# A change to a kernel

A Trainium2 kernel in Tile for eight cores. Each change is traced through the code before it is run; then its result is given, and at the end why.

## The inputs

From the reference program:

~~~python
D_MODEL = 1024
BATCH = 1
SEQ = 512
DEPTH = 2
DEC_BATCH = 1
DEC_SEQ = 256
PAST_LEN = 128
GRID_W = 64
CHUNK = 128
A_WIDTH = D_MODEL // 2
A_GROUPS = 4
A_GROUP_DIM = A_WIDTH // A_GROUPS
NA_HEADS = 8
NA_HEAD_DIM = (D_MODEL - A_WIDTH) // NA_HEADS
NA_WIDTH = NA_HEADS * NA_HEAD_DIM
NA_KH_MAX = 8
NA_KW = 16
DIFF_HEADS = 8
DIFF_HEAD_DIM = D_MODEL // DIFF_HEADS // 2
DIFF_WIDTH = DIFF_HEADS * 2 * DIFF_HEAD_DIM
D_FF = 4 * D_MODEL
Q_BLOCK = 128
LN_EPS = 1e-5
DEEPNORM_ALPHA = (2 * DEPTH) ** 0.25
DEEPNORM_BETA = (8 * DEPTH) ** -0.25
kernel_name = "hybrid_gmlp_natten_diffattn_encoder"
_first_inputs = setup_float32
_narrow_inputs = setup_float32
~~~

The reference program's inputs, by name, type and shape, before any split over the cores:

~~~text
x_prompt: bfloat16 [1, 512, 1024]
x_sample: bfloat16 [1, 256, 1024]
l0_w_in: bfloat16 [1024, 2560]
l0_w_out: bfloat16 [1024, 1024]
l0_gate_ln_g: bfloat16 [512]
l0_gate_ln_b: bfloat16 [512]
l0_w_spatial: bfloat16 [4, 128, 128]
l0_b_spatial: bfloat16 [4, 128]
l0_na_rpb: bfloat16 [8, 15, 31]
l0_ln1_g: bfloat16 [1024]
l0_ln1_b: bfloat16 [1024]
l0_w_ff1: bfloat16 [1024, 4096]
l0_w_ff2: bfloat16 [4096, 1024]
l0_ln2_g: bfloat16 [1024]
l0_ln2_b: bfloat16 [1024]
l1_w_in: bfloat16 [1024, 3072]
l1_w_out: bfloat16 [1024, 1024]
l1_lambda_q1: bfloat16 [64]
l1_lambda_k1: bfloat16 [64]
l1_lambda_q2: bfloat16 [64]
l1_lambda_k2: bfloat16 [64]
l1_subln_g: bfloat16 [128]
l1_ln1_g: bfloat16 [1024]
l1_ln1_b: bfloat16 [1024]
l1_w_ff1: bfloat16 [1024, 4096]
l1_w_ff2: bfloat16 [4096, 1024]
l1_ln2_g: bfloat16 [1024]
l1_ln2_b: bfloat16 [1024]
~~~

## The kernel

This version passes the check below. Parts that the changes do not touch are left out, as marked.

~~~python
import math
import ml_dtypes
import numpy as np
from concourse import bass, mybir
from concourse.kernels.custom_comms.operand import DstId, remote_transfer
from concourse.libnrt import PhysicalAddress, get_dma_mask_from_physical, logical_to_physical_core_id
BF = mybir.dt.bfloat16
F32 = mybir.dt.float32
ACT = mybir.ActivationFunctionType
ALU = mybir.AluOpType
AX = mybir.AxisListType
ALPHA = 4 ** 0.25
LAM_INIT = 0.8 - 0.6 * math.exp(-0.3)
EPS = 1e-5
BIG = 3.0e38
NEG = -1.0e9
GROUP = [list(range(8))]
def input_shard_spec():
    eight = ("core_a", "core_b", "hbm")
    return {
        "l0_w_ff1": (None, "hbm"),
        "l0_w_ff2": ("hbm", None),
# ... lines 23 to 29 left out
    }
def send(tc, cc, sem, peers):
    for arm in tc.SwitchCoreId([mybir.EngineType.Pool], n=256):
        me = arm.logical % 8
        todo = peers(me)
        if not todo:
            continue
        per = 16 // len(todo)
        taken, transfers = 0, []
        for rank, dst, src in todo:
            to = arm.logical - me + rank
            phys = logical_to_physical_core_id(to % 128, arm.node_id_4, trn_type="TRN2")
            pa = PhysicalAddress.from_phys(phys)
            free = get_dma_mask_from_physical(arm.pa.phys, phys) & ~taken
            lanes = sum(1 << e for e in [e for e in range(16) if free >> e & 1][:per])
            taken |= lanes
            transfers.append(
                remote_transfer(
                    dst_ids=[DstId(rid=pa.rid, pnc=pa.pnc)],
                    dma_engine_mask=lanes,
                    remote_sem=sem.sem,
                    src=src,
                    dst=dst,
                )
            )
        cc.remote_dma_fused(transfers)
def lanes_of(me, peer):
    return bin(get_dma_mask_from_physical(
        logical_to_physical_core_id(me, 0, trn_type="TRN2"),
        logical_to_physical_core_id(peer, 0, trn_type="TRN2"),
    )).count("1")
def kernel(tc, ins, outs):
    nc = tc.nc
    with tc.sbuf_pool(name="sb", bufs=1) as sb, tc.psum_pool(name="ps", bufs=1) as ps, tc.tile_pool(
        name="dr", bufs=1, space=bass.MemoryType.DRAM
    ) as dr:
        body(tc, nc, sb, ps, dr, ins, outs)
def body(tc, nc, sb, ps, dr, ins, outs):
    E = mybir.EngineType
    with tc.manual_schedule(engines={E.PE, E.Activation, E.DVE, E.Pool, E.SP}):
        Kernel(tc, nc, sb, ps, dr, ins, outs).run()
def after(tc, later, earlier):
    tc.add_manual_dep(
        later.ins,
        earlier.ins.name,
        mybir.DependencyInfo(mybir.DependencyClass.Sync, mybir.DependencyReason.DATA),
        reason="load order",
    )
class Kernel:
    def __init__(self, tc, nc, sb, ps, dr, ins, outs):
        self.tc, self.nc, self.sb, self.ps, self.dr, self.ins, self.outs = tc, nc, sb, ps, dr, ins, outs
        self.pe, self.dve, self.act, self.pool, self.sp = nc.tensor, nc.vector, nc.scalar, nc.gpsimd, nc.sync
        self.bulk = []
    def T(self, shape, dt, name, tag=None, bufs=None):
        kw = {}
        if tag:
            kw["tag"] = tag
        if bufs:
            kw["bufs"] = bufs
        return self.sb.tile(shape, dt, name=name, **kw)
    def bank(self, shape, dt, name):
        return self.ps.tile(shape, dt, name=name, tag="bank", bufs=8)
    def sem(self):
        return self.sems.pop(0)
    def load_bulk(self, out, in_, gate=None, depth=3):
        d = self.sp.dma_start(out=out, in_=in_)
        if gate is not None:
            after(self.tc, d, gate)
        if len(self.bulk) >= depth:
            after(self.tc, d, self.bulk[-depth])
        self.bulk.append(d)
    def wout_chunks(self, l):
        w = self.T([128, 8, 1024], BF, f"wo{l}", tag="wo")
        src = self.ins[f"l{l}_w_out"]
        chunks = []
        for q in range(8):
            if l == 0:
                h, c = q // 4, q % 4
                chunks.append(
                    (
                        w[64 * h : 64 * h + 64, 2 * c : 2 * c + 2],
                        src[512 * h + 128 * c : 512 * h + 128 * c + 128].rearrange("(r p) f -> p r f", p=64),
                    )
                )
            else:
                chunks.append((w[:, q], src[128 * q : 128 * q + 128]))
        return w, chunks
    def w1_chunks(self, l):
        w1, chunks = [], []
        for q in range(8):
            t = self.T([128, 8, 256], BF, f"w1_{l}_{q}", tag=f"w1_{q}")
            for h in range(2):
                src = self.ins[f"l{l}_w_ff1"][512 * h : 512 * h + 512, 256 * q : 256 * q + 256]
                chunks.append((t[:, 4 * h : 4 * h + 4], src.rearrange("(k p) c -> p k c", p=128)))
            w1.append(t)
        return w1, chunks
    def w2_chunks(self, l):
        w2, chunks = [], []
        for q in range(4):
            t = self.T([128, 16, 256], BF, f"w2_{l}_{q}", tag=f"w2_{q}")
            for h in range(4):
                src = self.ins[f"l{l}_w_ff2"][512 * h : 512 * h + 512, 256 * q : 256 * q + 256]
                chunks.append((t[:, 4 * h : 4 * h + 4], src.rearrange("(k p) c -> p k c", p=128)))
            w2.append(t)
        return w2, chunks
    def load_all(self, chunks, gate=None):
        for out, in_ in chunks:
            self.load_bulk(out, in_, gate)
            gate = None
    def warm(self, n):
        pt = self.bank([128, 128], F32, "warm")
        for _ in range(n):
            self.pe.matmul(pt[:], self.ones[:], self.ones[:], start=True, stop=True)
    def stats_mm(self, ysq):
        stat = self.bank([128, 2, 48], F32, "op_stat")
        for m in range(8):
            self.pe.matmul(stat[:], self.ones[:], ysq[:, m], start=(m == 0), stop=(m == 7))
        return stat
    def layer_norm(self, ysq, stat, gain, bias, out):
        dve, act, T = self.dve, self.act, self.T
        mean = stat[:, 0, :]
        m2 = T([128, 48], F32, "ln_m2", bufs=2)
        act.activation(m2[:], mean, ACT.Square)
        d = T([128, 8, 48], BF, "ln_d", bufs=2)
        sl = [slice(0, 4), slice(4, 8)]
        wide = lambda a: a.unsqueeze(1).to_broadcast([128, 4, 48])
        var = T([128, 48], F32, "ln_var", bufs=2)
        dve.scalar_tensor_tensor(var[:], stat[:, 1, :], EPS, m2[:], op0=ALU.add, op1=ALU.subtract)
        lnv = T([128, 48], F32, "ln_lnv", bufs=2)
        act.activation(lnv[:], var[:], ACT.Ln)
        rstd = T([128, 48], BF, "ln_rstd", bufs=2)
        act.activation(rstd[:], lnv[:], ACT.Exp, scale=-0.5)
        for j in sl:
            dve.tensor_tensor(d[:, j], ysq[:, j, 0], wide(mean), op=ALU.subtract)
        for j in sl:
            dve.tensor_tensor(d[:, j], d[:, j], wide(rstd[:]), op=ALU.mult)
            dve.tensor_tensor(d[:, j], d[:, j], gain[:, j], op=ALU.mult)
            dve.tensor_tensor(out[:, j], d[:, j], bias[:, j], op=ALU.add)
    def square(self, ysq, q):
        sl = slice(4 * q, 4 * q + 4)
        if q:
            self.dve.tensor_tensor(ysq[:, sl, 1], ysq[:, sl, 0], ysq[:, sl, 0], op=ALU.mult)
        else:
            self.act.activation(ysq[:, sl, 1], ysq[:, sl, 0], ACT.Square)
    def spread(self, lnc, l):
        out = []
        for v in range(4):
            t = self.T([128, 8, 48], BF, f"ln_w{l}_{v}", tag=f"ln_w{v}")
            c = 32 * l + 8 * v
            self.pool.tensor_copy(t[:], lnc[:, c : c + 8].unsqueeze(2).to_broadcast([128, 8, 48]))
            out.append(t)
        return out
    def out_proj_ln(self, l, rc, wo, xres, cols):
        tc, cc, dve = self.tc, self.cc, self.dve
        def proj(h, q):
            pt = self.bank([128, 4, 48], F32, "op_ps")
            for m in range(4):
                mm = 4 * q + m
                for r in range(8):
                    self.pe.matmul(
                        pt[:, m], wo[:, r, 128 * mm : 128 * mm + 128], rc[:, r, 48 * h : 48 * h + 48], start=(r == 0), stop=(r == 7)
                    )
            return pt
        def evac(h, q, pt):
            sl = slice(4 * q, 4 * q + 4)
            dve.scalar_tensor_tensor(ysq[h][:, sl, 0], xres[h][:, sl], ALPHA, pt[:], op0=ALU.mult, op1=ALU.add)
            self.square(ysq[h], q)
        def norm(h, stat):
            xp = self.x1p[l][h]
            self.layer_norm(ysq[h], stat, cols[0], cols[1], xp[:, 0])
            s = self.sem()
            send(tc, cc, s, lambda me: [(me ^ 1, xp[:, 1], xp[:, 0])])
            cc.wait_inc(s, 16, acquire=[xp[:, 1]])
        ysq = [self.T([128, 8, 2, 48], BF, "op_ysq", bufs=2) for h in range(2)]
        p = proj(0, 0)
        evac(0, 0, p)
        evac(0, 1, proj(0, 1))
        p = proj(1, 0)
        stat = self.stats_mm(ysq[0])
        p1 = proj(1, 1)
        norm(0, stat)
        self.warm(14)
        def second():
            evac(1, 0, p)
            evac(1, 1, p1)
            norm(1, self.stats_mm(ysq[1]))
        return second
    def ffn(self, l, w1, w2, cols, dst, second, each, late, started=None, between=None):
        tc, cc, pe, act, dve, T = self.tc, self.cc, self.pe, self.act, self.dve, self.T
        hid = T([128, 16, 2, 2, 48], BF, f"h{l}", tag="h")
        def up(h, sides, q, n):
            xp = self.x1p[l][h]
            m = len(sides)
            pt = self.bank([128, n, m, 48], F32, "f1_ps")
            for k0 in (0, 4):
                for b in range(n):
                    bb = n * q + b
                    for k in range(k0, k0 + 4):
                        i = pe.matmul(
                            pt[:, b],
                            w1[bb // 2][:, k, 128 * (bb % 2) : 128 * (bb % 2) + 128],
                            xp[:, sides[0] : sides[0] + m, k, :],
                            start=(k == 0 and b == 0),
                            stop=(k == 7),
                            skip_group_check=True,
                        )
            return i, pt
        def act2(h, sides, q, n, pt):
            m = len(sides)
            r = T([128, n, m, 48], F32, "f1_r", bufs=3)
            act.activation(r[:], pt[:], ACT.Relu)
            dve.tensor_tensor(hid[:, n * q : n * q + n, sides[0] : sides[0] + m, h, :], r[:], r[:], op=ALU.mult)
        i, pt = up(0, (0,), 0, 8)
        second()
        if started:
            started(i)
        act2(0, (0,), 0, 8, pt)
        act2(0, (0,), 1, 8, up(0, (0,), 1, 8)[1])
        for q in range(2):
            act2(0, (1,), q, 8, up(0, (1,), q, 8)[1])
        for q in range(4):
            act2(1, (0, 1), q, 4, up(1, (0, 1), q, 4)[1])
        def down(q, side, h0, nh, late=16, pt=None, blocks=(0, 1, 2, 3)):
            if pt is None:
                pt = self.bank([128, 4, nh, 48], F32, "f2_ps")
            for k0, k1 in ((0, late), (late, 16)):
                for b in blocks:
                    w = w2[2 * q + b // 2]
                    for k in range(k0, k1):
                        pe.matmul(
                            pt[:, b],
                            w[:, k, 128 * (b % 2) : 128 * (b % 2) + 128],
                            hid[:, k, side, h0 : h0 + nh, :],
                            start=(k == 0 and b == 0),
                            stop=(k == 15),
                            skip_group_check=True,
                        )
            return pt
        def partner(q):
            pt = down(q, 1, 0, 2, 12)
            part = T([128, 4, 2, 48], BF, "f2_part", bufs=2)
            act.copy(part[:], pt[:])
            s = self.sem()
            rcv = self.prt[l][q]
            send(tc, cc, s, lambda me: [(me ^ 1, rcv[:], part[:])])
            cc.wait_inc(s, 16, acquire=[rcv[:]])
        def resid(h, q):
            t = T([128, 4, 48], F32, "f2_t", bufs=4)
            dve.scalar_tensor_tensor(
                t[:], self.x1p[l][h][:, 0, 4 * q : 4 * q + 4], ALPHA, self.prt[l][q][:, :, h, :], op0=ALU.mult, op1=ALU.add
            )
            return t
        def total(h, q, pt, t):
            sl = slice(4 * q, 4 * q + 4)
            dve.tensor_tensor(ysq[h][:, sl, 0], t[:], pt[:, :, 0, :], op=ALU.add)
            self.square(ysq[h], q)
        def norm(h, stat):
            self.layer_norm(ysq[h], stat, cols[2], cols[3], dst[h][:])
        if between:
            between()
        ysq = [T([128, 8, 2, 48], BF, "op_ysq", bufs=2) for h in range(2)]
        partner(0)
        partner(1)
        p0 = down(0, 0, 0, 1)
        t = [[None, None], [None, None]]
        t[0][0] = resid(0, 0)
        total(0, 0, p0, t[0][0])
        p1 = down(1, 0, 0, 1)
        for h, q in ((0, 1), (1, 0), (1, 1)):
            t[h][q] = resid(h, q)
        total(0, 1, p1, t[0][1])
        p0 = down(0, 0, 1, 1, blocks=(0, 1))
        stat = self.stats_mm(ysq[0])
        p0 = down(0, 0, 1, 1, pt=p0, blocks=(2, 3))
        p1 = down(1, 0, 1, 1)
        norm(0, stat)
        if not late:
            each(0)
        total(1, 0, p0, t[1][0])
        total(1, 1, p1, t[1][1])
        if late:
            each(0)
        stat = self.stats_mm(ysq[1])
        norm(1, stat)
        each(1)
    def turn(self, src_tok, seq):
        if seq == 0:
            self.mT = self.T([128, 8, 2, 48], BF, "mT", bufs=2)
        n, t0, f0, f = ((4, 0, 0, 32), (2, 4, 32, 16))[seq]
        pt = self.bank([128, n, 128], BF, "mt_ps")
        for i in range(n):
            self.pe.transpose(pt[:, i], src_tok[:, t0 + i], self.ident[:])
        src = pt[:].rearrange("p i x -> p (i x)").rearrange("p (s h f) -> p s h f", s=8, h=2)
        eng = self.act.copy if seq == 0 else self.dve.tensor_copy
        return eng(self.mT[:, :, :, f0 : f0 + f], src)
    def to_owner(self, rc):
        cc = self.cc
        s = self.sem()
        n = cc.remote_dma_broadcast_einops(
            rc[:], self.mT[:].rearrange("p s h f -> p s (h f)"), remote_sem=s, rearrange="R p S f -> S p R f"
        )
        cc.wait_inc(s, n, acquire=[rc[:]])
    def scores(self, lhsT, kT, c0, nk):
        pS = self.bank([128, 512], F32, "s_ps")
        self.pe.matmul(pS[:, 0:nk], lhsT, kT[:, c0 : c0 + nk], start=True, stop=True)
        return pS
    def biased(self, pS, nk, table):
        z = self.T([128, 512], F32, "z", tag="xn", bufs=6)
        nm = self.T([128, 1], F32, "nm", bufs=8)
        self.dve.tensor_tensor_reduce(
            z[:, 0:nk], pS[:, 0:nk], table, scale=1.0, scalar=BIG, op0=ALU.add, op1=ALU.min, accum_out=nm[:]
        )
        return z, nm
    def soft(self, znm, nk, tag, su):
        z, nm = znm
        P = self.T([128, 512], BF, "P" + tag, bufs=3)
        self.act.activation(P[:, 0:nk], z[:, 0:nk], ACT.Exp, scale=-1.0, bias=nm[:], accum_out=su)
        return P
    def run(self):
        tc, nc, ins, outs, T, bank = self.tc, self.nc, self.ins, self.outs, self.T, self.bank
        pe, dve, act, pool, sp = self.pe, self.dve, self.act, self.pool, self.sp
        st_all = T([128, 8, 12], F32, "st_all")
        rc0 = T([128, 8, 96], BF, "rc0")
        rc1 = T([128, 8, 96], BF, "rc1")
        self.x1p = x1p = [[T([128, 2, 8, 48], BF, f"x1p{l}_{h}") for h in range(2)] for l in range(2)]
        self.prt = prt = [[T([128, 4, 2, 48], BF, f"prt{l}_{q}") for q in range(2)] for l in range(2)]
        fin = T([128, 8, 1024], BF, "fin")
        xT1 = fin[:, 0:6, :].rearrange("p a b -> p (a b)").rearrange("p (h j r k t) -> p h j r k t", h=2, j=2, r=8, k=4)
        xn = []
        def load_x(i):
            t = T([128, 1024], BF, f"xn{i}", tag="xn", bufs=6)
            src = ins["x_prompt"][0, 128 * i : 128 * i + 128] if i < 4 else ins["x_sample"][0, 128 * (i - 4) : 128 * (i - 4) + 128]
            sp.dma_start(out=t[:], in_=src)
            xn.append(t)
        win0 = T([128, 8, 5, 64], BF, "win0", tag="h")
        self.ones = ones = T([128, 128], BF, "ones")
        dve.memset(ones[:], 1.0 / 1024.0)
# ... lines 367 to 372 left out
        rdram = self.dr.tile([1, 672], BF, name="rdram")
# ... lines 374 to 376 left out
        act.preload_act_table_set("gelu_apprx_tanh_and_others")
        pid = sp.partition_id()
        def load_win0(slot, j):
            sp.dma_start(
                out=win0[:, :, slot, :],
                in_=ins["l0_w_in"][:, bass.ds(pid * 64 + 512 * j, 64)].rearrange("(k p) c -> p k c", p=128),
            )
# ... lines 384 to 409 left out
        sp.dma_start(out=wsp[:], in_=ins["l0_w_spatial"][0])
        bsp = T([128, 1], BF, "bsp")
        sp.dma_start(out=bsp[:], in_=ins["l0_b_spatial"][0].unsqueeze(1))
        glg = T([128, 64], BF, "glg")
        sp.dma_start(out=glg[:], in_=ins["l0_gate_ln_g"][:].partition_broadcast(128))
        glb = T([128, 64], BF, "glb")
        sp.dma_start(out=glb[:], in_=ins["l0_gate_ln_b"][:].partition_broadcast(128))
        small = []
        lnr = T([64, 128], BF, "lnr")
# ... lines 419 to 422 left out
        lamv = []
        for nm in ("q1", "k1", "q2", "k2"):
            t = T([128, 64], BF, f"lam{nm}")
            small.append((t[:], ins[f"l1_lambda_{nm}"][:].partition_broadcast(128)))
# ... lines 427 to 431 left out
        small.append((slope[:], slope_d[bass.ds(pid, 1), :].broadcast_to([128, 1])))
        epst = T([128, 1], F32, "epst")
        pool.memset(epst[:], EPS)
        b40 = T([128, 1], F32, "b40")
        pool.memset(b40[:], -20.0 * math.log(2.0))
        q0 = T([128, 768], BF, "q0", tag="q0")
        k0 = T([128, 768], BF, "k0", tag="k0")
        cm = tc.collective(
            replica_groups=GROUP,
            shared_outs=[st_all[:], rc0[:], rc1[:], fin[:]] + [t[:] for l in prt for t in l] + [t[:] for l in x1p for t in l],
            sems=28,
        )
        with cm as cc:
            self.cc = cc
            self.sems = list(cc.sems)
            sem = self.sem
            xT = T([128, 8, 768], BF, "xT", tag="xT")
            vu = T([128, 6, 128], F32, "vu")
            V0 = T([128, 6, 64], BF, "V0")
            def flip(i):
                c = slice(128 * i, 128 * i + 128)
                for h in range(2):
                    pt = bank([128, 4, 128], BF, "xt_ps")
                    for k in range(4):
                        kk = 4 * h + k
                        pe.transpose(pt[:, k], xn[i][:, 128 * kk : 128 * kk + 128], ident[:])
                    if h == 0:
                        act.copy(xT[:, 0:4, c], pt[:])
                    else:
                        dve.tensor_copy(xT[:, 4:8, c], pt[:])
            def proj(p):
                pv = bank([128, 2, 192], F32, "v_ps")
                for i in range(2):
                    c = slice(256 * p + 128 * i, 256 * p + 128 * i + 128)
                    for k in range(8):
                        pe.matmul(pv[:, i], xT[:, k, c], win0[:, k, 0:3, :], start=(k == 0), stop=(k == 7))
                act.activation(vu[:, 2 * p : 2 * p + 2], pv[:, :, 0:128], ACT.Gelu_apprx_tanh)
                dve.tensor_copy(V0[:, 2 * p : 2 * p + 2], pv[:, :, 128:192])
            def qk(c0, n):
                half = n // 2
                pq = []
                for j in range(2):
                    p = bank([128, 256], F32, "qk_ps")
                    c = slice(c0 + half * j, c0 + half * j + half)
                    for k in range(8):
                        pe.matmul(p[:, 0:half], win0[:, k, 3:5, :], xT[:, k, c], start=(k == 0), stop=(k == 7))
                    pq.append((p, c))
                return pq
            def qk_copy(c0, n, pq):
                half = n // 2
                for j in range(2):
                    p, c = pq[j]
                    if j == 0:
                        act.activation(q0[0:64, c], p[0:64, 0:half], ACT.Copy, scale=-0.125)
                    dve.tensor_copy(k0[0:64, c], p[64:128, 0:half])
                    if j == 1:
                        act.activation(q0[0:64, c], p[0:64, 0:half], ACT.Copy, scale=-0.125)
            st = T([128, 2, 6], F32, "st")
            vsq = T([128, 6, 64], F32, "vsq", tag="gs")
            def gate_stats(a, b):
                dve.tensor_reduce(st[:, 0, a:b], vu[:, a:b, 0:64], axis=AX.X, op=ALU.add)
                dve.tensor_tensor(vsq[:, a:b], vu[:, a:b, 0:64], vu[:, a:b, 0:64], op=ALU.mult)
                dve.tensor_reduce(st[:, 1, a:b], vsq[:, a:b], axis=AX.X, op=ALU.add)
            def share_stats():
                sg_ = sem()
                n = cc.remote_dma_broadcast_einops(
                    st_all[:], st[:].rearrange("p a b -> p (a b)"), remote_sem=sg_, repeat="R p f -> S p R f"
                )
                cc.wait_inc(sg_, n, acquire=[st_all[:]])
            flip(0)
            flip(1)
# ... lines 503 to 530 left out
            def tile_of(i):
                seq = 0 if i < 4 else 1
                c0, nk, kt0 = (0, 512, 0) if seq == 0 else (512, 256, 4)
                return i - 4 * seq, c0, nk, kt0, nk // 128
            S, P, PT = {}, {}, {}
            def na_b(i):
                a, c0, nk, kt0, nb = tile_of(i)
                S[i] = bank([128, 512], F32, "s_ps")
                pe.matmul(S[i][:, 0:nk], revt[:], wrev[:, 7 - 2 * a : 7 - 2 * a + nk // 64], start=True, stop=False)
            def na_s(i):
                a, c0, nk, kt0, nb = tile_of(i)
                if i not in S:
                    na_b(i)
                pe.matmul(S[i][:, 0:nk], q0[0:64, 128 * i : 128 * i + 128], k0[0:64, c0 : c0 + nk], start=False, stop=True)
            def na_bias(i):
                a, c0, nk, kt0, nb = tile_of(i)
                nm = T([128, 1], F32, "nm", bufs=8)
                dve.tensor_reduce(nm[:], S[i][:, 0:nk], axis=AX.X, op=ALU.min)
                S[i] = S[i], nm
            def na_soft(i):
                a, c0, nk, kt0, nb = tile_of(i)
                P[i] = self.soft(S[i], nk, "a", su0[:, i : i + 1])
# ... lines 553 to 556 left out
            def gate_pre():
                pool.tensor_copy(bsf[:], bsp[:])
                b2 = T([128, 64], F32, "g_b2")
                pool.tensor_scalar(b2[:], glb[:], rows[:], bsf[:], op0=ALU.mult, op1=ALU.add)
                u = vu[:, :, 64:128]
                pool.tensor_tensor(ub[:], u, b2[:].unsqueeze(1).to_broadcast([128, 6, 64]), op=ALU.mult)
                pool.tensor_tensor(up[:], u, glg[:].unsqueeze(1).to_broadcast([128, 6, 64]), op=ALU.mult)
# ... lines 564 to 579 left out
            def gate_mix():
                pm = bank([128, 6, 64], F32, "mix_ps")
                pe.matmul(pm[:], wsT[:], vl[:], start=True, stop=True)
                dve.tensor_tensor(up[:], up[:], pm[:], op=ALU.mult)
                dve.tensor_tensor(mtok[:, :, 0:64], up[:], ub[:], op=ALU.add)
            def na_flip1(i):
                a, c0, nk, kt0, nb = tile_of(i)
                S[i] = pt = bank([128, 4, 128], BF, "pt_ps")
                for b in range(nb):
                    pe.transpose(pt[:, b], P[i][:, 128 * b : 128 * b + 128], ident[:])
            def na_flip2(i):
                a, c0, nk, kt0, nb = tile_of(i)
                PT[i] = T([128, 4, 128], BF, "PT", bufs=2)
                (dve.tensor_copy if i == 4 else act.copy)(PT[i][:, 0:nb], S[i][:, 0:nb])
            def na_out1(i):
                a, c0, nk, kt0, nb = tile_of(i)
                P[i] = po = bank([128, 64], F32, "o_ps")
                for b in range(nb):
                    pe.matmul(po[:], PT[i][:, b], V0[:, kt0 + b], start=(b == 0), stop=(b == nb - 1))
            def na_out2(i):
                rs = T([128, 1], F32, "rs", bufs=4)
                dve.reciprocal(rs[:], su0[:, i : i + 1])
                dve.tensor_scalar(mtok[:, i, 64:128], P[i][:], rs[:], None, op0=ALU.mult)
# ... lines 603 to 620 left out
            for t in range(8):
# ... lines 622 to 641 left out
                if t == 7:
                    self.turn(mtok, 0)
            last = self.turn(mtok, 1)
            self.to_owner(rc0)
            self.load_all(w1_0c[8:] + w2_0c[:6], last)
            plc = bank([128, 64], BF, "lnc_ps")
            pe.transpose(plc[:], lnr[:], ident[0:64, 0:64])
            lnc = T([128, 64], BF, "lnc")
            act.copy(lnc[:], plc[:])
            cols0 = self.spread(lnc, 0)
            self.warm(14)
            second = self.out_proj_ln(0, rc0, wo0, [xown[:, h] for h in range(2)], cols0)
            win1 = T([128, 8, 3, 128], BF, "win1", tag="xT")
            win1_c = []
            for j in range(3):
                for h in range(2):
                    src = ins["l1_w_in"][512 * h : 512 * h + 512, bass.ds(pid * 128 + 1024 * j, 128)]
                    win1_c.append((win1[:, 4 * h : 4 * h + 4, j, :], src.rearrange("(k p) c -> p k c", p=128)))
            dist = T([128, 896], F32, "dist", tag="scr")
            pool.iota(dist[:], pattern=[[1, 896]], base=-384, channel_multiplier=-1, allow_small_or_imprecise_dtypes=True)
            q1 = T([128, 768], BF, "q1", tag="q0")
            x2 = [T([128, 8, 48], BF, f"x2_{h}") for h in range(2)]
            def gather(h, j):
                s = sem()
                n = cc.remote_dma_broadcast_einops(
                    xT1[:, h, j].rearrange("p r k t -> p r (k t)"),
                    x2[h][:, 4 * j : 4 * j + 4].rearrange("p k t -> p (k t)"),
                    remote_sem=s,
                    repeat="R p f -> S p R f",
                )
                cc.wait_inc(s, n, acquire=[xT1[:, h, j]])
            W = {}
            def started0(i):
                self.load_all(w2_0c[6:] + win1_c, i)
            def between0():
                W["w1"], c = self.w1_chunks(1)
                self.load_all(c[:4])
                W["rest"] = c[4:]
                constants()
            def constants():
                sgf = T([128, 128], F32, "sgf")
                pool.tensor_scalar(sgf[:], sg[:], 1.0 - LAM_INIT, None, op0=ALU.mult)
                W["alibi"] = alibi = T([128, 896], F32, "alibi", tag="tab")
                act.activation(alibi[:], dist[:], ACT.Abs, scale=slope[:])
                e = []
                for j in range(2):
                    prod = T([128, 64], F32, f"lprod{j}")
                    ls = T([128, 1], F32, f"ls{j}")
                    dve.tensor_tensor(prod[:], lamv[2 * j][:], lamv[2 * j + 1][:], op=ALU.mult)
                    dve.tensor_reduce(ls[:], prod[:], axis=AX.X, op=ALU.add)
                    le = T([128, 1], F32, f"le{j}")
                    act.activation(le[:], ls[:], ACT.Exp)
                    e.append(le)
                nlam = T([128, 1], F32, "nlam")
                dve.scalar_tensor_tensor(nlam[:], e[1][:], -LAM_INIT, e[0][:], op0=ALU.add, op1=ALU.subtract)
                lident = T([128, 128], F32, "lident")
                pool.tensor_scalar(lident[:], ident[:], nlam[:], None, op0=ALU.mult)
                W["sgf"], W["nlam"], W["lident"] = sgf, nlam, lident
            self.ffn(0, w1_0, w2_0, cols0, x2, second, lambda h: [gather(h, j) for j in range(2)], False, started=started0, between=between0)
            w1_1, alibi, sgf, nlam, lident = W["w1"], W["alibi"], W["sgf"], W["nlam"], W["lident"]
            k1 = T([128, 768], BF, "k1", tag="k0")
            vT1 = T([128, 768], BF, "vT1", tag="PTv")
            V1 = T([128, 6, 128], BF, "V1")
            for h in range(2):
                pq = bank([128, 8, 48], F32, "q1_ps")
                pk = bank([128, 8, 48], F32, "k1_ps")
                pv = bank([128, 8, 48], F32, "v1_ps")
                for k in range(8):
                    f, l = k == 0, k == 7
                    x = xT1[:, h, k // 4, :, k % 4, :]
                    last = pe.matmul(pq[:], win1[:, k, 0], x, start=f, stop=l)
                    if h == 0 and k == 5:
                        w2_1, w2_1c = self.w2_chunks(1)
                        wo1, wo1_c = self.wout_chunks(1)
                        self.load_all(W["rest"] + wo1_c + w2_1c[:1], last)
                    pe.matmul(pk[:], win1[:, k, 1], x, start=f, stop=l)
                    pe.matmul(pv[:], win1[:, k, 2], x, start=f, stop=l)
                for c0, n, f0 in ((0, 512, 0), (512, 256, 32)):
                    f = n // 16
                    def nat(t):
                        return t[:, c0 : c0 + n].rearrange("p (r h t) -> p r h t", r=8, h=2)[:, :, h, :]
                    act.activation(nat(q1), pq[:, :, f0 : f0 + f], ACT.Copy, scale=-0.125)
                    dve.tensor_copy(nat(k1), pk[:, :, f0 : f0 + f])
                for c0, n, f0 in ((0, 512, 0), (512, 256, 32)):
                    f = n // 16
                    act.copy(nat(vT1), pv[:, :, f0 : f0 + f])
            W["vt"] = vt = bank([128, 6, 128], BF, "vt_ps")
            def turn_v():
                for b in range(6):
                    pe.transpose(vt[:, b], vT1[:, 128 * b : 128 * b + 128], ident[:])
                dve.tensor_copy(V1[:], vt[:])
            dtok = T([128, 6, 128], BF, "dtok", tag="mtok")
            su1 = T([128, 2, 6], F32, "su1")
            ssq = T([128, 6], F32, "ssq")
            S, P, PT, O = {}, {}, {}, {}
            def da_s(i):
                a, c0, nk, kt0, nb = tile_of(i)
                S[i] = [self.scores(q1[64 * n : 64 * n + 64, 128 * i : 128 * i + 128], k1[64 * n : 64 * n + 64], c0, nk) for n in range(2)]
            def da_bias(i):
                a, c0, nk, kt0, nb = tile_of(i)
                tab = alibi[:, 384 - 128 * a : 384 - 128 * a + nk]
                S[i] = [self.biased(S[i][n], nk, tab) for n in range(2)]
            def da_soft(i):
                a, c0, nk, kt0, nb = tile_of(i)
                P[i] = [self.soft(S[i][n], nk, "ab"[n], su1[:, n, i : i + 1]) for n in range(2)]
            D, R = {}, {}
            epsu = T([128, 6], F32, "epsu")
            def da_mix(i):
                D[i] = T([128, 128], BF, "D", bufs=3)
                r = T([128, 1], F32, "recip", bufs=4)
                dve.reciprocal(r[:], su1[:, 1, i : i + 1])
                if i < 4:
                    ratio = T([128, 1], F32, "ratio", bufs=4)
                    pool.tensor_scalar(ratio[:], su1[:, 0, i : i + 1], r[:], nlam[:], op0=ALU.mult, op1=ALU.mult)
                    pool.tensor_scalar(D[i][:], ident[:], ratio[:], None, op0=ALU.mult)
                else:
                    dve.tensor_scalar(D[i][:], lident[:], su1[:, 0, i : i + 1], r[:], op0=ALU.mult, op1=ALU.mult)
                pool.tensor_scalar(epsu[:, i : i + 1], su1[:, 0, i : i + 1], su1[:, 0, i : i + 1], EPS * 2.0 ** -40, op0=ALU.mult, op1=ALU.mult)
            def da_flip1(i):
                a, c0, nk, kt0, nb = tile_of(i)
                S[i] = pt = bank([128, 4, 128], F32, "dpt_ps")
                for b in range(nb):
                    pe.matmul(pt[:, b], P[i][0][:, 128 * b : 128 * b + 128], ident[:], start=True, stop=False)
                    pe.matmul(pt[:, b], P[i][1][:, 128 * b : 128 * b + 128], D[i][:], start=False, stop=True)
            def da_flip2(i):
                a, c0, nk, kt0, nb = tile_of(i)
                PT[i] = T([128, 4, 128], BF, "PT", bufs=2)
                (act.copy if i in (1, 3) else dve.tensor_copy)(PT[i][:, 0:nb], S[i][:, 0:nb])
            def da_out1(i):
                a, c0, nk, kt0, nb = tile_of(i)
                O[i] = po = bank([128, 128], F32, "do_ps")
                for b in range(nb):
                    pe.matmul(po[:], PT[i][:, b], V1[:, kt0 + b], start=(b == 0), stop=(b == nb - 1))
            def da_sq(i):
                junk = T([128, 128], BF, "junk", bufs=1)
                act.activation(junk[:], O[i][:], ACT.Square, accum_out=ssq[:, i : i + 1])
            def da_rms(a, b):
                n = b - a
                ar = T([128, 4], F32, "ar", bufs=2)
                dve.scalar_tensor_tensor(ar[:, 0:n], ssq[:, a:b], 2.0 ** -47, epsu[:, a:b], op0=ALU.mult, op1=ALU.add)
                lr = T([128, 4], F32, "lr", bufs=2)
                act.activation(lr[:, 0:n], ar[:, 0:n], ACT.Ln)
                rr = T([128, 4], F32, "rr", bufs=2)
                act.activation(rr[:, 0:n], lr[:, 0:n], ACT.Exp, scale=-0.5, bias=b40[:])
                for i in range(n):
                    D[a + i] = rr[:, i : i + 1]
            def da_norm(i):
                dve.scalar_tensor_tensor(dtok[:, i], O[i][:], D[i], sgf[:], op0=ALU.mult, op1=ALU.mult)
            da_s(0)
            da_s(1)
            da_bias(0)
            for t in range(9):
                if 0 <= t - 1 < 6:
                    da_mix(t - 1)
                if 0 <= t - 3 < 6:
                    da_out1(t - 3)
                if t + 2 < 6:
                    da_s(t + 2)
                if 0 <= t - 1 < 6:
                    da_flip1(t - 1)
                if t + 1 < 6:
                    da_bias(t + 1)
                if t == 0:
                    turn_v()
                if t < 6:
                    da_soft(t)
                if 0 <= t - 2 < 6:
                    da_flip2(t - 2)
                for i in {4: (0,), 5: (1,), 6: (2, 3), 7: (4,), 8: (5,)}.get(t, ()):
                    da_sq(i)
                if t == 7:
                    da_rms(0, 4)
                    self.warm(4)
                if t == 8:
                    da_norm(0)
                    da_norm(1)
# ... lines 818 to 821 left out
                    self.turn(dtok, 0)
            last = self.turn(dtok, 1)
            self.to_owner(rc1)
            self.load_all(w2_1c[1:], last)
            self.warm(24)
            cols1 = self.spread(lnc, 1)
            second = self.out_proj_ln(1, rc1, wo1, x2, cols1)
            xo = [T([128, 8, 48], BF, f"xo{h}") for h in range(2)]
            total = sum(min(16, lanes_of(me, 0)) for me in range(1, 8))
            y0 = outs[0][0].rearrange("(c h t) f -> t c h f", h=2, t=32)
            y1 = outs[1][0].rearrange("(c h t) f -> t c h f", h=2, t=16)
            def finish(h, j):
                row = 64 * h
                pt = bank([48, 4, 128], BF, "fin_ps")
                for m in range(4):
                    pe.transpose(pt[:, m], xo[h][:, 4 * j + m], ident[:])
                c = slice(512 * j, 512 * j + 512)
                (act.copy if j or h == 0 else dve.tensor_copy)(fin[row : row + 48, 0, c], pt[:])
                s = sem()
                send(tc, cc, s, lambda me: [] if me == 0 else [(0, fin[row : row + 48, me, c], fin[row : row + 48, 0, c])])
                for arm in tc.SwitchCoreId([mybir.EngineType.Pool], n=256):
                    if arm.logical % 8 == 0:
                        cc.wait_inc(s, total, acquire=[fin[row : row + 48, 1:8, c]])
                if h == 0 and j == 0:
                    return
                if h == 0:
                    c = slice(0, 1024)
                with tc.If(pid == 0):
                    sp.dma_start(out=y0[:, :, h, c], in_=fin[row : row + 32, :, c])
                    sp.dma_start(out=y1[:, :, h, c], in_=fin[row + 32 : row + 48, :, c])
            self.ffn(1, w1_1, w2_1, cols1, xo, second, lambda h: [finish(h, j) for j in range(2)], True)
~~~

## The check

Each version is built for the chip and then run in the instruction-level simulator with its race detector on. The run must end, and the outputs must be finite and agree with the reference within bounds. A version can fail by a data race, a semaphore race, a deadlock, NaN or inf, wrong values, a read of memory that it has not written, or a refusal by the build. The simulator fills memory that was never written with NaN and refuses most reads of bytes that still belong to an earlier tile. Tile gives a tile its slot at its first write; tiles of one tag take their slots in the order in which the code first writes them, while other ready work may be reordered; a deadlock over slots is found when the kernel is built.

## Change 1, to the kernel above

~~~diff
--- before.py
+++ after.py
@@ -140,9 +140,10 @@
         pt = self.bank([128, 128], F32, "warm")
         for _ in range(n):
             self.pe.matmul(pt[:], self.ones[:], self.ones[:], start=True, stop=True)
-    def stats_mm(self, ysq):
-        stat = self.bank([128, 2, 48], F32, "op_stat")
-        for m in range(8):
+    def stats_mm(self, ysq, m0=0, m1=8, stat=None):
+        if stat is None:
+            stat = self.bank([128, 2, 48], F32, "op_stat")
+        for m in range(m0, m1):
             self.pe.matmul(stat[:], self.ones[:], ysq[:, m], start=(m == 0), stop=(m == 7))
         return stat
     def layer_norm(self, ysq, stat, gain, bias, out):
@@ -165,12 +166,12 @@
             dve.tensor_tensor(d[:, j], d[:, j], wide(rstd[:]), op=ALU.mult)
             dve.tensor_tensor(d[:, j], d[:, j], gain[:, j], op=ALU.mult)
             dve.tensor_tensor(out[:, j], d[:, j], bias[:, j], op=ALU.add)
-    def square(self, ysq, q):
-        sl = slice(4 * q, 4 * q + 4)
-        if q:
+    def square(self, ysq, m0, m1):
+        sl = slice(m0, m1)
+        if m0 == 0:
+            self.act.activation(ysq[:, sl, 1], ysq[:, sl, 0], ACT.Square)
+        else:
             self.dve.tensor_tensor(ysq[:, sl, 1], ysq[:, sl, 0], ysq[:, sl, 0], op=ALU.mult)
-        else:
-            self.act.activation(ysq[:, sl, 1], ysq[:, sl, 0], ACT.Square)
     def spread(self, lnc, l):
         out = []
         for v in range(4):
@@ -181,19 +182,22 @@
         return out
     def out_proj_ln(self, l, rc, wo, xres, cols):
         tc, cc, dve = self.tc, self.cc, self.dve
-        def proj(h, q):
-            pt = self.bank([128, 4, 48], F32, "op_ps")
-            for m in range(4):
-                mm = 4 * q + m
+        def proj(h, m0, m1, pt=None):
+            if pt is None:
+                pt = self.bank([128, 4, 48], F32, "op_ps")
+            for m in range(m0, m1):
                 for r in range(8):
                     self.pe.matmul(
-                        pt[:, m], wo[:, r, 128 * mm : 128 * mm + 128], rc[:, r, 48 * h : 48 * h + 48], start=(r == 0), stop=(r == 7)
+                        pt[:, m % 4], wo[:, r, 128 * m : 128 * m + 128], rc[:, r, 48 * h : 48 * h + 48], start=(r == 0), stop=(r == 7)
                     )
             return pt
-        def evac(h, q, pt):
-            sl = slice(4 * q, 4 * q + 4)
-            dve.scalar_tensor_tensor(ysq[h][:, sl, 0], xres[h][:, sl], ALPHA, pt[:], op0=ALU.mult, op1=ALU.add)
-            self.square(ysq[h], q)
+        def evac(h, m0, m1, pt):
+            sl = slice(m0, m1)
+            a = m0 % 4
+            dve.scalar_tensor_tensor(
+                ysq[h][:, sl, 0], xres[h][:, sl], ALPHA, pt[:, a : a + m1 - m0], op0=ALU.mult, op1=ALU.add
+            )
+            self.square(ysq[h], m0, m1)
         def norm(h, stat):
             xp = self.x1p[l][h]
             self.layer_norm(ysq[h], stat, cols[0], cols[1], xp[:, 0])
@@ -201,17 +205,20 @@
             send(tc, cc, s, lambda me: [(me ^ 1, xp[:, 1], xp[:, 0])])
             cc.wait_inc(s, 16, acquire=[xp[:, 1]])
         ysq = [self.T([128, 8, 2, 48], BF, "op_ysq", bufs=2) for h in range(2)]
-        p = proj(0, 0)
-        evac(0, 0, p)
-        evac(0, 1, proj(0, 1))
-        p = proj(1, 0)
-        stat = self.stats_mm(ysq[0])
-        p1 = proj(1, 1)
+        evac(0, 0, 4, proj(0, 0, 4))
+        evac(0, 4, 6, proj(0, 4, 6))
+        stat = self.stats_mm(ysq[0], 0, 4)
+        evac(0, 6, 8, proj(0, 6, 8))
+        self.stats_mm(ysq[0], 4, 6, stat)
+        p = proj(1, 0, 3)
+        self.stats_mm(ysq[0], 6, 8, stat)
+        proj(1, 3, 4, p)
+        p1 = proj(1, 4, 8)
         norm(0, stat)
         self.warm(14)
         def second():
-            evac(1, 0, p)
-            evac(1, 1, p1)
+            evac(1, 0, 4, p)
+            evac(1, 4, 8, p1)
             norm(1, self.stats_mm(ysq[1]))
         return second
     def ffn(self, l, w1, w2, cols, dst, second, each, late, started=None, between=None):
@@ -279,10 +286,11 @@
                 t[:], self.x1p[l][h][:, 0, 4 * q : 4 * q + 4], ALPHA, self.prt[l][q][:, :, h, :], op0=ALU.mult, op1=ALU.add
             )
             return t
-        def total(h, q, pt, t):
-            sl = slice(4 * q, 4 * q + 4)
-            dve.tensor_tensor(ysq[h][:, sl, 0], t[:], pt[:, :, 0, :], op=ALU.add)
-            self.square(ysq[h], q)
+        def total(h, m0, m1, pt, t):
+            sl = slice(m0, m1)
+            a = slice(m0 % 4, m0 % 4 + m1 - m0)
+            dve.tensor_tensor(ysq[h][:, sl, 0], t[:, a], pt[:, a, 0, :], op=ALU.add)
+            self.square(ysq[h], m0, m1)
         def norm(h, stat):
             self.layer_norm(ysq[h], stat, cols[2], cols[3], dst[h][:])
         if between:
@@ -291,25 +299,25 @@
         partner(0)
         partner(1)
         p0 = down(0, 0, 0, 1)
-        t = [[None, None], [None, None]]
-        t[0][0] = resid(0, 0)
-        total(0, 0, p0, t[0][0])
+        total(0, 0, 4, p0, resid(0, 0))
         p1 = down(1, 0, 0, 1)
-        for h, q in ((0, 1), (1, 0), (1, 1)):
-            t[h][q] = resid(h, q)
-        total(0, 1, p1, t[0][1])
+        t = [[None, resid(0, 1)], [resid(1, 0), resid(1, 1)]]
+        total(0, 4, 8, p1, t[0][1])
         p0 = down(0, 0, 1, 1, blocks=(0, 1))
         stat = self.stats_mm(ysq[0])
-        p0 = down(0, 0, 1, 1, pt=p0, blocks=(2, 3))
-        p1 = down(1, 0, 1, 1)
+        down(0, 0, 1, 1, pt=p0, blocks=(2, 3))
+        p1 = down(1, 0, 1, 1, blocks=(0, 1))
+        p2 = down(1, 0, 1, 1, blocks=(2, 3))
         norm(0, stat)
         if not late:
             each(0)
-        total(1, 0, p0, t[1][0])
-        total(1, 1, p1, t[1][1])
+        total(1, 0, 4, p0, t[1][0])
+        total(1, 4, 6, p1, t[1][1])
+        stat = self.stats_mm(ysq[1], 0, 6)
+        total(1, 6, 8, p2, t[1][1])
+        self.stats_mm(ysq[1], 6, 8, stat)
         if late:
             each(0)
-        stat = self.stats_mm(ysq[1])
         norm(1, stat)
         each(1)
     def turn(self, src_tok, seq):
@@ -353,8 +361,12 @@
         rc1 = T([128, 8, 96], BF, "rc1")
         self.x1p = x1p = [[T([128, 2, 8, 48], BF, f"x1p{l}_{h}") for h in range(2)] for l in range(2)]
         self.prt = prt = [[T([128, 4, 2, 48], BF, f"prt{l}_{q}") for q in range(2)] for l in range(2)]
-        fin = T([128, 8, 1024], BF, "fin")
-        xT1 = fin[:, 0:6, :].rearrange("p a b -> p (a b)").rearrange("p (h j r k t) -> p h j r k t", h=2, j=2, r=8, k=4)
+        fin = [T([128, 8, 512], BF, f"fin{j}") for j in range(2)]
+        xv = [
+            fin[j][:, 0:6, :].rearrange("p a b -> p (a b)").rearrange("p (h r k t) -> p h r k t", h=2, r=8, k=4) for j in range(2)
+        ]
+        def xT1(h, k):
+            return xv[k // 4][:, h, :, k % 4, :]
         xn = []
         def load_x(i):
             t = T([128, 1024], BF, f"xn{i}", tag="xn", bufs=6)
@@ -438,7 +450,7 @@
         k0 = T([128, 768], BF, "k0", tag="k0")
         cm = tc.collective(
             replica_groups=GROUP,
-            shared_outs=[st_all[:], rc0[:], rc1[:], fin[:]] + [t[:] for l in prt for t in l] + [t[:] for l in x1p for t in l],
+            shared_outs=[st_all[:], rc0[:], rc1[:]] + [t[:] for t in fin] + [t[:] for l in prt for t in l] + [t[:] for l in x1p for t in l],
             sems=28,
         )
         with cm as cc:
@@ -664,12 +676,12 @@
             def gather(h, j):
                 s = sem()
                 n = cc.remote_dma_broadcast_einops(
-                    xT1[:, h, j].rearrange("p r k t -> p r (k t)"),
+                    xv[j][:, h].rearrange("p r k t -> p r (k t)"),
                     x2[h][:, 4 * j : 4 * j + 4].rearrange("p k t -> p (k t)"),
                     remote_sem=s,
                     repeat="R p f -> S p R f",
                 )
-                cc.wait_inc(s, n, acquire=[xT1[:, h, j]])
+                cc.wait_inc(s, n, acquire=[xv[j][:, h]])
             W = {}
             def started0(i):
                 self.load_all(w2_0c[6:] + win1_c, i)
@@ -702,31 +714,39 @@
             k1 = T([128, 768], BF, "k1", tag="k0")
             vT1 = T([128, 768], BF, "vT1", tag="PTv")
             V1 = T([128, 6, 128], BF, "V1")
-            for h in range(2):
-                pq = bank([128, 8, 48], F32, "q1_ps")
-                pk = bank([128, 8, 48], F32, "k1_ps")
-                pv = bank([128, 8, 48], F32, "v1_ps")
-                for k in range(8):
-                    f, l = k == 0, k == 7
-                    x = xT1[:, h, k // 4, :, k % 4, :]
-                    last = pe.matmul(pq[:], win1[:, k, 0], x, start=f, stop=l)
-                    if h == 0 and k == 5:
-                        w2_1, w2_1c = self.w2_chunks(1)
-                        wo1, wo1_c = self.wout_chunks(1)
-                        self.load_all(W["rest"] + wo1_c + w2_1c[:1], last)
-                    pe.matmul(pk[:], win1[:, k, 1], x, start=f, stop=l)
-                    pe.matmul(pv[:], win1[:, k, 2], x, start=f, stop=l)
-                for c0, n, f0 in ((0, 512, 0), (512, 256, 32)):
+            pieces = ((0, 512, 0), (512, 256, 32))
+            def nat(t, h, c0, n):
+                return t[:, c0 : c0 + n].rearrange("p (r h t) -> p r h t", r=8, h=2)[:, :, h, :]
+            def qkv(pt, j, h, ks):
+                for k in ks:
+                    i = pe.matmul(pt[:], win1[:, k, j], xT1(h, k), start=(k == 0), stop=(k == 7))
+                return i
+            def qk_out(h, pq, pk):
+                for c0, n, f0 in pieces:
                     f = n // 16
-                    def nat(t):
-                        return t[:, c0 : c0 + n].rearrange("p (r h t) -> p r h t", r=8, h=2)[:, :, h, :]
-                    act.activation(nat(q1), pq[:, :, f0 : f0 + f], ACT.Copy, scale=-0.125)
-                    dve.tensor_copy(nat(k1), pk[:, :, f0 : f0 + f])
-                for c0, n, f0 in ((0, 512, 0), (512, 256, 32)):
-                    f = n // 16
-                    act.copy(nat(vT1), pv[:, :, f0 : f0 + f])
-            W["vt"] = vt = bank([128, 6, 128], BF, "vt_ps")
+                    act.activation(nat(q1, h, c0, n), pq[:, :, f0 : f0 + f], ACT.Copy, scale=-0.125)
+                    dve.tensor_copy(nat(k1, h, c0, n), pk[:, :, f0 : f0 + f])
+            def v_out(h, pv):
+                for c0, n, f0 in pieces:
+                    act.copy(nat(vT1, h, c0, n), pv[:, :, f0 : f0 + n // 16])
+            w2_1, w2_1c = self.w2_chunks(1)
+            wo1, wo1_c = self.wout_chunks(1)
+            pts = [bank([128, 8, 48], F32, f"{n}1_ps") for n in "qkv"]
+            for k in range(8):
+                for j in range(3):
+                    last = qkv(pts[j], j, 0, (k,))
+                if k == 5:
+                    self.load_all(W["rest"] + wo1_c + w2_1c[:1], last)
+            qk_out(0, pts[0], pts[1])
+            v_out(0, pts[2])
+            pts = [bank([128, 8, 48], F32, f"{n}1_ps") for n in "qkv"]
+            for k in range(8):
+                for j in range(2):
+                    qkv(pts[j], j, 1, (k,))
+            qk_out(1, pts[0], pts[1])
+            qkv(pts[2], 2, 1, range(4))
             def turn_v():
+                vt = bank([128, 6, 128], BF, "vt_ps")
                 for b in range(6):
                     pe.transpose(vt[:, b], vT1[:, 128 * b : 128 * b + 128], ident[:])
                 dve.tensor_copy(V1[:], vt[:])
@@ -788,6 +808,7 @@
             def da_norm(i):
                 dve.scalar_tensor_tensor(dtok[:, i], O[i][:], D[i], sgf[:], op0=ALU.mult, op1=ALU.mult)
             da_s(0)
+            qkv(pts[2], 2, 1, range(4, 8))
             da_s(1)
             da_bias(0)
             for t in range(9):
@@ -801,10 +822,11 @@
                     da_flip1(t - 1)
                 if t + 1 < 6:
                     da_bias(t + 1)
-                if t == 0:
-                    turn_v()
                 if t < 6:
                     da_soft(t)
+                if t == 0:
+                    v_out(1, pts[2])
+                    turn_v()
                 if 0 <= t - 2 < 6:
                     da_flip2(t - 2)
                 for i in {4: (0,), 5: (1,), 6: (2, 3), 7: (4,), 8: (5,)}.get(t, ()):
@@ -835,18 +857,15 @@
                 pt = bank([48, 4, 128], BF, "fin_ps")
                 for m in range(4):
                     pe.transpose(pt[:, m], xo[h][:, 4 * j + m], ident[:])
-                c = slice(512 * j, 512 * j + 512)
-                (act.copy if j or h == 0 else dve.tensor_copy)(fin[row : row + 48, 0, c], pt[:])
+                f = fin[j]
+                (act.copy if j or h == 0 else dve.tensor_copy)(f[row : row + 48, 0], pt[:])
                 s = sem()
-                send(tc, cc, s, lambda me: [] if me == 0 else [(0, fin[row : row + 48, me, c], fin[row : row + 48, 0, c])])
+                send(tc, cc, s, lambda me: [] if me == 0 else [(0, f[row : row + 48, me], f[row : row + 48, 0])])
                 for arm in tc.SwitchCoreId([mybir.EngineType.Pool], n=256):
                     if arm.logical % 8 == 0:
-                        cc.wait_inc(s, total, acquire=[fin[row : row + 48, 1:8, c]])
-                if h == 0 and j == 0:
-                    return
-                if h == 0:
-                    c = slice(0, 1024)
+                        cc.wait_inc(s, total, acquire=[f[row : row + 48, 1:8]])
+                c = slice(512 * j, 512 * j + 512)
                 with tc.If(pid == 0):
-                    sp.dma_start(out=y0[:, :, h, c], in_=fin[row : row + 32, :, c])
-                    sp.dma_start(out=y1[:, :, h, c], in_=fin[row + 32 : row + 48, :, c])
+                    sp.dma_start(out=y0[:, :, h, c], in_=f[row : row + 32])
+                    sp.dma_start(out=y1[:, :, h, c], in_=f[row + 32 : row + 48])
             self.ffn(1, w1_1, w2_1, cols1, xo, second, lambda h: [finish(h, j) for j in range(2)], True)
~~~

### Trace

1. Hunks in order.
 - `stats_mm` gains `m0, m1, stat`: one bank, matmul group may be issued in parts.
 - `square` takes a block range; ACT when `m0 == 0`, else DVE.
 - `out_proj_ln`: `proj` and `evac` by block range; blocks 4-5 and 6-7 of half 0 get separate banks; half 1's first bank is filled 0-2, then 3.
 - `ffn`: `total` by range; half 1's second down-projection splits into `p1` (blocks 0,1) and `p2` (blocks 2,3, own bank); stats split 0-6, 6-8.
 - `fin` becomes two tiles [128, 8, 512]; `xT1` becomes a function over views `xv`; `shared_outs` and `gather` follow.
 - Layer 1 q/k/v rewritten: half 1's v moves after q/k, its k 4-7 after `da_s(0)`, its copy and `turn_v` after `da_soft(0)`; `vt` allocated inside `turn_v`.
 - `finish` uses `fin[j]`, one output pair per call.

2. Split statistics. In `out_proj_ln` the calls are (0,4), (4,6), (6,8) on the same `stat`. `start=(m == 0)` falls at m=0 only and `stop` at m=7. Between parts the PE runs `proj(0, 6, 8)` and `proj(1, 0, 3)`. Does a `start` there clear `stat`'s bits? Per the Trainium skill's PSUM page, a start clears only its own 2 KiB bank on the quadrants written, and each `self.bank` tile is its own bank. The partial sum survives. Each part reads `ysq[:, m]` after the matching `evac`: (0,4) after evac 0-4, (4,6) after evac 4-6, (6,8) after evac 6-8.

3. Indices of `proj`/`evac`. `proj(0, 6, 8)` writes `pt[:, 2]` and `pt[:, 3]`; `evac(0, 6, 8, ...)` has `a = 2`, so it reads `pt[:, 2:4]`. `evac(0, 4, 6)` reads 0:2. Every column group has its own `start=(r == 0)`. `proj(1, 3, 4, p)` starts column 3 in a bank whose columns 0-2 are complete; only bits go, not data, and nothing adds to those columns again. They were closed before that start.

4. `down` with a new bank. The lines:
 `p1 = down(1, 0, 1, 1, blocks=(0, 1))`
 `p2 = down(1, 0, 1, 1, blocks=(2, 3))`
 Inside, `pt is None` for both, so each takes a new bank [128, 4, 1, 48]. The flag is `start=(k == 0 and b == 0)`. For `p1`: b=0, k=0 starts and clears the bank; b=1 finds clear bits and overwrites. For `p2`: b runs over 2 and 3, so the condition is false at k=0, at a middle k=8 and at k=15. Does any other matmul put a start into `p2`'s tile? `down(0, 0, 1, 1, pt=p0, blocks=(2, 3))` goes into a bank already started by b=0; `p2` is passed nowhere else except `total`. No start reaches it. `skip_group_check=True` also removes the group check.

5. What then is in the bank? `p2` writes fp32 columns 96..191 on 128 partitions. Without a start, each element adds where the written bit is set and overwrites where it is clear; the skill's PSUM page says a group without a first flag accumulates onto what an earlier matmul left. The question is whether those bits could be clear. First bank writes in `ffn`: up(1), `second`'s stat(2), up(3), up(4), up(5), four ups of half 1 (6-9), partner 0 (10), partner 1 (11), p0 (12), p1 (13), p0 again (14), stat (15), p1 again (16), p2 (17). With eight slots taken in turn, 17 lands on 9's slot: `up(1, (0, 1), 3, 4)`, [128, 4, 2, 48], columns 0..383 all written, bits set. So `p2` would hold the wanted sum plus FFN pre-activations.

6. Does another slot choice rescue it? Banks 6-14 and 16 have columns 96..191 fully written (192 or 384 columns). Only a statistics bank writes 96 columns and leaves 96..191 clear: number 15 is still live because `norm(0, stat)` comes later, and number 2 is fifteen allocations old. A clear bank would need an unusual reuse, in both layers. The exact slot rule is not shown, so this stays possible but unlikely.

7. Who reads it: `total(1, 6, 8, p2, t[1][1])`, `a = 2:4`, adds `pt[:, 2:4, 0, :]` into `ysq[1][:, 6:8, 0]`, which also feeds the statistics and so all of half 1's layer norm. The stale values are finite, written by earlier matmuls, so no NaN arises. They are pre-activations from 1024-long products, not rounding-sized.

8. `fin` views. 6·512 = 3072 = 2·8·4·48, matching `xv`'s rearrangement; the two tiles total 16 KiB per partition, as one did. `gather(h, j)` fills `xv[j][:, h]`; `xT1(h, k)` reads `xv[k // 4][:, h, :, k % 4, :]`. Same element mapping as the old j index. Both tiles are in `shared_outs`. Could a peer overwrite `fin` on core 0 while `xT1` is being read? A peer's `finish` depends on `rc1` from core 0, which follows core 0's attention, hence its q/k/v matmuls. Ordered.

9. q/k/v. Half 1's `pts[2]` gets start at k=0 and stop at k=7, with `da_s(0)` into other banks between. `v_out(1)` precedes `turn_v`, whose transposes read all of `vT1`; V1 is first read by `da_out1(0)` at t=3. Live banks at t=0: `pts[2]`, two for tile 1, two for tile 2, then `vt`, tile 0's pair being freed by `da_bias(0)`: at most eight. PE's `turn_v` waits only on ACT work queued after `da_soft(0)`, which needs `da_bias(0)`. No cycle. `load_all` is gated on a k=5 matmul already issued.

10. `finish`. Output per j is [32, 8, 512] and [16, 8, 512] against `c` of 512 columns; each follows its own `wait_inc(s, total, ...)`. The number of `sem()` calls is unchanged.

11. Weighing. The only fault found is `p2`'s missing start, met in layer 0 and again in layer 1. It gives finite wrong sums for feature blocks 6 and 7 of half 1 and a disturbed norm. A refused stale read is the less likely alternative form. Forecast: the run ends with values away from the reference.

Verdict before the run: it gives wrong values (chance of passing: 6 in 100).

### Result

The version read memory that it had not written, or went out of bounds.

~~~text
concourse.bass_interp.WorkerFailure: Worker process crashed during simulation: 3 (exit code 1), 4 (exit code 1)
Worker 3 raised RuntimeError: Attempt to read data for psum tensor f2_ps_2777 (id: 73) accessed memory that's potentially conflicting with
- f1_ps_1808 (line 91, id: 65)
~~~

## Trying a fix

Steps 4 and 5 found this: `f2_ps_2777` (id 73) is `p2`, which `blocks=(2, 3)` leaves without a start. Its accumulation therefore reads bytes of `f1_ps_1808` (id 65), eight ids earlier, as 17 and 9 predict. Whichever block opens a new bank must carry the start.

~~~diff
--- before.py
+++ after.py
@@ -258,4 +258,5 @@
             act2(1, (0, 1), q, 4, up(1, (0, 1), q, 4)[1])
         def down(q, side, h0, nh, late=16, pt=None, blocks=(0, 1, 2, 3)):
+            first = blocks[0] if pt is None else None
             if pt is None:
                 pt = self.bank([128, 4, nh, 48], F32, "f2_ps")
@@ -267,6 +268,6 @@
                             pt[:, b],
                             w[:, k, 128 * (b % 2) : 128 * (b % 2) + 128],
-                            hid[:, k, side, h0 : h0 + nh, :],
-                            start=(k == 0 and b == 0),
+                                hid[:, k, side, h0 : h0 + nh, :],
+                                start=(k == 0 and b == first),
                             stop=(k == 15),
                             skip_group_check=True,
~~~

`p2` now starts at block 2, k 0, and block 3 overwrites on clear bits. The call with `pt=p0` gets `first` as None, so it does not clear the bits of blocks 0 and 1. All other calls start at block 0 as before. No tile or semaphore is added. The remaining risk is a second fault in the split `fin` tiles or the moved `turn_v`, which the crash in layer 0 could have hidden; steps 8 to 10 argue against it. Chance of passing: 85 in 100.

The patched version passed the check.

The run confirms that the start flag was the fault and that no second fault lay behind it; the patched version was not run on a chip. The patch cures: the fresh bank is opened by its own first block, and nothing of the change is given up. Filling `p1`'s bank with blocks 2 and 3 would also do, at the price of the separate bank. The "crash in layer 0" named in the try is inferred, as the message names no layer.

## Why change 1 failed

By the Trainium skill's PSUM page, a matmul without `first_mm` adds to what is in PSUM where an earlier matmul left the bit set. Before the change the test `b == 0` was enough: each new bank ran block 0 first, and `blocks=(2, 3)` came only with `pt=p0`, a bank already started. A chip would add the stale sums and raise no error: harm.

The trace in hindsight. Steps 4 and 5 reached the cause, and step 5 the earlier tile. Step 11 went wrong: "A refused stale read is the less likely alternative form." It assumed that the simulator lets an accumulation add another tile's leftovers and that only the final comparison notices. The check's own text says that the simulator "refuses most reads of bytes that still belong to an earlier tile"; adding where a bit is set reads those bytes, so the run stops before any output is compared. Wrong sums are what the chip would give.

Step 6 has a false item as well: bank 16, `p1 = down(1, 0, 1, 1, blocks=(0, 1))`, does not have columns 96..191 written. It writes 0..95, and its start clears the bits of the rest, so "Only a statistics bank writes 96 columns and leaves 96..191 clear" is false too. That bank is still live when `p2` is filled, since `total(1, 4, 6, p1, t[1][1])` comes later, so the conclusion stands. The count of 17 bank tiles holds on a recount.

To carry over. When an accumulation helper is called on a sub-range with a fresh PSUM bank, check that its start condition can be true for that sub-range; if not, the first matmul adds to the earlier tile's data wherever the written bit is still set, a read that this simulator refuses before any value is compared.
